# A change to a kernel

A Trainium2 kernel in Tile. Each change is traced through the code before it is run; then its result is given, and at the end why.

## The inputs

From the reference program:

~~~python
D_MODEL = 1024
BATCH = 1
SEQ = 256
DEPTH = 2
D_MIX = D_MODEL
HEAD_DIM = 64
A_HEADS = 6
A_DIM = A_HEADS * HEAD_DIM
IDX_HEADS = 4
IDX_DIM = 64
TOPK_MAX = 256
Q_BLOCK = 128
B_HEADS = 6
B_DK = 64
B_DV = 64
B_DIM = B_HEADS * B_DV
HGRN_CHUNK = 64
C_GROUPS = 4
C_DIM = D_MIX - A_DIM - B_DIM
C_GROUP_DIM = C_DIM // C_GROUPS
C_CHUNK = 128
ROPE_THETA = 10000.0
F_DENSE = 2816
N_EXPERTS = 8
TOP_K = 2
F_EXPERT = 3584
N_DENSE = (DEPTH + 1) // 2
N_MOE = DEPTH // 2
EPS = 1e-6
IN_WIDTHS = (A_DIM, HEAD_DIM, HEAD_DIM, IDX_HEADS * IDX_DIM, IDX_DIM, IDX_HEADS, B_HEADS * B_DK, B_HEADS * B_DK, B_HEADS * B_DV, B_HEADS * B_DV, 2 * C_DIM)
IN_DIM = sum(IN_WIDTHS)
kernel_name = "hybrid_dsa_hgrn2_gmlp_moe_block"
_drawn_inputs = setup_inputs
def setup_inputs(seed: int = 0) -> dict:
    key = jax.random.key(seed)
    ks = jax.random.split(key, 24)
    nrm = lambda k, shape, s: jax.random.normal(k, shape, jnp.float32) * s
    x = nrm(ks[0], (BATCH, SEQ, D_MODEL), 1.0)
    c = nrm(ks[1], (BATCH, D_MODEL), 1.0)
    offsets = jax.random.randint(ks[2], (BATCH, 1), 0, 4096, dtype=jnp.int32)
    positions = offsets + jnp.arange(SEQ, dtype=jnp.int32)[None, :]
    return {
        "x": x,
        "c": c,
        "positions": positions,
        "w_ada": nrm(ks[3], (DEPTH, D_MODEL, 6 * D_MODEL), 0.5 * D_MODEL ** -0.5),
        "b_ada": nrm(ks[4], (DEPTH, 6 * D_MODEL), 0.02),
        "g_norm_mix": 1.0 + nrm(ks[5], (DEPTH, D_MODEL), 0.02),
        "g_norm_ffn": 1.0 + nrm(ks[6], (DEPTH, D_MODEL), 0.02),
        "w_in": nrm(ks[7], (DEPTH, D_MODEL, IN_DIM), D_MODEL ** -0.5),
        "w_out": nrm(ks[8], (DEPTH, D_MIX, D_MODEL), D_MIX ** -0.5),
        "hgrn_lb_logits": nrm(ks[9], (DEPTH, B_HEADS * B_DK), 0.5),
        "hgrn_out_norm": 1.0 + nrm(ks[10], (DEPTH, B_DV), 0.02),
        "gmlp_vnorm_g": 1.0 + nrm(ks[11], (DEPTH, C_DIM), 0.02),
        "gmlp_vnorm_b": nrm(ks[12], (DEPTH, C_DIM), 0.02),
        "gmlp_w_s": nrm(ks[13], (DEPTH, C_GROUPS, C_CHUNK, C_CHUNK), C_CHUNK ** -0.5),
        "gmlp_b_s": 1.0 + nrm(ks[14], (DEPTH, C_GROUPS, C_CHUNK), 0.02),
        "ffn_w_gate": nrm(ks[15], (N_DENSE, D_MODEL, F_DENSE), D_MODEL ** -0.5),
        "ffn_w_up": nrm(ks[16], (N_DENSE, D_MODEL, F_DENSE), D_MODEL ** -0.5),
        "ffn_w_down": nrm(ks[17], (N_DENSE, F_DENSE, D_MODEL), F_DENSE ** -0.5),
        "moe_w_router": nrm(ks[18], (N_MOE, D_MODEL, N_EXPERTS), D_MODEL ** -0.5),
        "moe_w_gate": nrm(ks[19], (N_MOE, N_EXPERTS, D_MODEL, F_EXPERT), D_MODEL ** -0.5),
        "moe_w_up": nrm(ks[20], (N_MOE, N_EXPERTS, D_MODEL, F_EXPERT), D_MODEL ** -0.5),
        "moe_w_down": nrm(ks[21], (N_MOE, N_EXPERTS, F_EXPERT, D_MODEL), F_EXPERT ** -0.5),
        "g_final": 1.0 + nrm(ks[22], (D_MODEL,), 0.02),
    }
def setup_inputs(seed=0):
    import zlib
    import numpy as np
    out = dict(_drawn_inputs(seed))
    spreads = {}
    factors = {'g_norm_mix': 3.318,
     'g_norm_ffn': 3.084,
     'hgrn_out_norm': 7.275,
     'gmlp_vnorm_g': 8.0,
     'gmlp_vnorm_b': 23.982,
     'gmlp_b_s': 8.0,
     'g_final': 8.046}
    for name, (base, spread) in spreads.items():
        noise = np.random.default_rng([zlib.crc32(name.encode()), seed]).standard_normal(out[name].shape)
        drawn = base * np.exp(spread * noise) if base else spread * noise
        out[name] = __import__('jax').numpy.asarray(drawn.astype(out[name].dtype))
    for name, factor in factors.items():
        out[name] = (out[name] * factor).astype(out[name].dtype)
    return out
~~~

## The kernel

This version passes the check below. Parts that the changes do not touch are left out, as marked.

~~~python
import math
from contextlib import ExitStack
import concourse.bass as bass
import concourse.tile as tile
from concourse import mybir
from concourse._compat import with_exitstack
F32 = mybir.dt.float32
F32R = mybir.dt.float32r
BF16 = mybir.dt.bfloat16
I32 = mybir.dt.int32
U32 = mybir.dt.uint32
AF = mybir.ActivationFunctionType
OP = mybir.AluOpType
AX = mybir.AxisListType
PSUM = bass.MemoryType.PSUM
P = 128
S = 256
D = 1024
KC = D // P
NL = 2
F_DENSE = 2816
F_EXP = 3584
NE = 8
NTOP = 64
EPS = 1e-6
LEVELS = (64, 32, 16, 8, 4, 2, 1)
FINE = LEVELS[2:]
G_BF, G_BG, G_BQ, G_IQ, G_TB, G_AQ, G_CU, G_CV = range(8)
WARM = 4
GROUPS = "bf bg bq iq tb aq cu cv".split()
C_ID, C_TRI, C_ONE, C_IOTA = (P * i for i in range(4))
C_MEAN = 4 * P
C_I8 = C_MEAN + 1
C_HALF = C_I8 + NE
C_FRQ = C_HALF + 1
C_SGN = C_FRQ + 1
C_RHO = C_SGN + 1
C_W = C_RHO + NE
F_SW32, F_SW64, F_INV, F_TRIL = (P * i for i in range(4))
F_RST = 4 * P
F_BLK = F_RST + S
F_W = F_BLK + 2
NEG = -1.0e30
ORDER = ["bf bg bq iq ada ada tb ada aq cu cv ada", "bf iq bq tb aq cu bg cv"]
AHEAD = 3
ADA1 = 11
PRIORITY = {"hgrn": 60}
CYCLE = "raw hold late1 raw raw late2 raw sp0 sp1 sp2".split()
CAP = 96
TURNS = [7, 6, 0, 5, 1, 4, 2, 3]
PARTS = [(1, 64, 0), (2, 32, 64)]
NEXT = 4
SENT = -3.0e38
MAGIC = 12582912.0
TWO_PI_A = 6.28125
TWO_PI_B = 0.0019350051879882812
TWO_PI_C = 2.0 * math.pi - TWO_PI_A - TWO_PI_B
@with_exitstack
def trunk(ctx: ExitStack, tc: tile.TileContext, I, out):
    nc = tc.nc
    V, A, G, T = nc.vector, nc.scalar, nc.gpsimd, nc.tensor
    base = ctx.enter_context(tc.tile_pool(name="base", bufs=1))
    rawp = ctx.enter_context(tc.tile_pool(name="rawp", bufs=4))
    hold = ctx.enter_context(tc.tile_pool(name="hold", bufs=1))
    tiny = ctx.enter_context(tc.tile_pool(name="tiny", bufs=2))
    front = ctx.enter_context(ExitStack())
    wp = front.enter_context(tc.tile_pool(name="wp", bufs=4))
    fbase = front.enter_context(tc.tile_pool(name="fbase", bufs=1))
    fp = front.enter_context(tc.tile_pool(name="fp", bufs=1))
    sml = front.enter_context(tc.tile_pool(name="sml", bufs=2))
    ps = ctx.enter_context(tc.tile_pool(name="ps", bufs=1, space=PSUM))
    def ph(name, w=512):
        return ps.tile([P, 512], F32, tag="ph", name=name, bufs=2)[:, :w]
    def pt(name, w=512):
        return ps.tile([P, 512], F32, tag="pt", name=name, bufs=2)[:, :w]
    def pb(name, w=512):
        return ps.tile([P, 512], F32, tag="pb", name=name, bufs=3)[:, :w]
    def pc(name, w=512):
        return ps.tile([P, 512], F32, tag="pc", name=name, bufs=1)[:, :w]
    late1 = hold.tile([P, 4096], F32, tag="late1", name="late1")
    late2 = hold.tile([P, 4096], F32, tag="late2", name="late2")
    def three(t, i, n=3):
        return t[:, i * S:(i + n) * S].rearrange("p (a s) -> p a s", a=n)
# ... lines 84 to 87 left out
    R_ = three(late2, 0, 6)
# ... lines 89 to 91 left out
    def load_raw(src, name, cuts=1):
        n = 1
        for s in src.shape[1:]:
            n *= s
        t = rawp.tile([P, 4096], F32, tag="raw", name=name)
        v = t[:, :n]
        if len(src.shape) == 3:
            src = src.rearrange("p k n -> p (k n)")
        n //= cuts
        for i in range(cuts):
            nc.sync.dma_start(v[:, i * n:(i + 1) * n], src[:, i * n:(i + 1) * n])
        return v
    def late(ins):
        tc.keep_in_program_order(ins)
    def split(v, name, pin=False):
        n = v.shape[1]
        hi = wp.tile([P, 1024], F32R, tag="whi", name="h_" + name)[:, :n]
        lo = wp.tile([P, 1024], F32R, tag="wlo", name="l_" + name)[:, :n]
        A.copy(hi, v)
        x = V.tensor_tensor(lo, v, hi.bitcast(F32), op=OP.subtract)
        if pin:
            late(x)
        return hi, lo
    def mm3(o, a, b, first, last):
        T.matmul(o, a[0], b[0], start=first, stop=False)
        T.matmul(o, a[1], b[0], start=False, stop=False)
        T.matmul(o, a[0], b[1], start=False, stop=last)
    condb = fbase.tile([P, D], F32, name="condb")
    nc.sync.dma_start(condb, I["c"].to_broadcast([P, D]))
    bada = fbase.tile([P, NL, 48], F32, name="bada")
    A.dma_start(bada, I["b_ada"])
    gn = base.tile([P, 2 * NL + 1, KC], F32, name="gn")
    A.dma_start(gn, I["gn"])
    cst = base.tile([P, C_W], F32, name="cst")
    G.dma_start(cst, I["cst"])
    csf = fbase.tile([P, F_W], F32, name="csf")
    xT = base.tile([P, KC, S], F32, name="xT")
    A.dma_start(xT, I["xT"])
    posi = fp.tile([P, S], I32, tag="rz", name="posi", bufs=2)
    G.dma_start(posi, I["pos"].to_broadcast([P, S]))
    lbl = fbase.tile([P, NL, 3], F32, name="lbl")
    G.dma_start(lbl, I["lbl"])
    lmask = fbase.tile([P, len(FINE), 64], I32, name="lmask")
    gv = fbase.tile([P, NL, 2, 2], F32, name="gv")
    onorm = fbase.tile([P, NL], F32, name="onorm")
    wr = fbase.tile([P, KC, NE], F32, name="wr")
    ident = cst[:, C_ID:C_ID + P]
    ones = cst[:, C_ONE:C_ONE + P]
    iota = cst[:, C_IOTA:C_IOTA + P]
    def rsqrt(x, n, name, pool=tiny):
        a = pool.tile([P, n], F32, tag=f"rs_a{n}", name="rsa" + name)
        y = pool.tile([P, n], F32, tag=f"rs_y{n}", name="rsy" + name)
        V.tensor_scalar(a, x, EPS, None, op0=OP.add)
        G.tensor_tensor(y, a, cst[:, C_HALF:C_HALF + 1].to_broadcast([P, n]), op=OP.pow)
        return y
    A.activation(condb, condb, AF.Silu)
    mods = [[(base if l else fbase).tile([P, KC], F32, name=f"mod{l}_{i}") for i in range(6)] for l in range(NL)]
    def ada(l, j):
        w = load_raw(I["w_ada"][l, j], f"ada{l}_{j}", 4 if l == 0 and j < 4 else 1)
        i, c = j // 2, 4 * (j % 2)
        m = mods[l][i]
        for q in range(4):
            sc = w[:, q * D:(q + 1) * D]
            V.tensor_tensor_reduce(sc, sc, condb, scale=1.0, scalar=0.0,
                                   op0=OP.mult, op1=OP.add, accum_out=m[:, c + q:c + q + 1])
        V.tensor_tensor(m[:, c:c + 4], m[:, c:c + 4], bada[:, l, 4 * j:4 * j + 4], op=OP.add)
    def ada_steps(l, j):
# ... lines 159 to 162 left out
        for q in range(4):
            sc = w[:, q * D:(q + 1) * D]
            x = V.tensor_tensor_reduce(sc, sc, condb, scale=1.0, scalar=0.0,
                                       op0=OP.mult, op1=OP.add, accum_out=m[:, c + q:c + q + 1])
            late(x)
            if q < 3:
                yield
        V.tensor_tensor(m[:, c:c + 4], m[:, c:c + 4], bada[:, l, 4 * j:4 * j + 4], op=OP.add)
    def mod(l, i):
        return mods[l][i]
    class Norm:
        def __init__(self, name, bank=pc, tmp=None, direct=False):
            self.name, self.n, self.bank, self.route, self.direct = name, 0, bank, None, direct
            self.tmp = tmp or (lambda k: sml.tile([P, S], F32, tag="sq", name=f"sq{name}{k}", bufs=2))
        def mean(self, v, first, last):
            for t in range(2):
                T.matmul(self.acc[:, t:t + 1], v[:, t * P:(t + 1) * P], cst[:, C_MEAN:C_MEAN + 1],
                         start=first and t == 0, stop=last, skip_group_check=True)
        def square(self, k):
# ... lines 182 to 184 left out
            if first and not self.direct:
                s_ = self.sum = sml.tile([P, S], F32, tag="sqs", name="sqs" + self.name, bufs=1)
            else:
                s_ = self.tmp(k)
            A.activation(s_, xT[:, k], AF.Square)
            if self.direct:
                self.mean(s_, first, last)
# ... lines 192 to 199 left out
            self.n += 1
        def rsqrt(self):
            return rsqrt(self.acc[:, 0:2], 2, self.name)
        def factor(self):
            y = self.rsqrt()
            rb = pb("rb" + self.name, S)
            for t in range(2):
                T.matmul(rb[:, t * P:(t + 1) * P], y[:, t:t + 1].to_broadcast([P, P]), ident, start=True, stop=True)
            return rb
    def norm_mod(norm, gain, sc, sh, name):
        rb = norm.factor()
        tc.no_sync_barrier()
        am = sml.tile([P, KC], F32, tag="am", name="am" + name)
        V.scalar_tensor_tensor(am, sc, 1.0, gain, op0=OP.add, op1=OP.mult)
        both = hold.tile([P, 2, KC, S], F32R, tag="hold", name="h" + name)
        hi, lo = both[:, 0], both[:, 1]
        for k in range(KC):
            v = R_[:, k] if k < 6 else fp.tile([P, S], F32, tag="score", name=f"nv{name}{k}", bufs=2)
            V.scalar_tensor_tensor(v, xT[:, k], am[:, k:k + 1], rb, op0=OP.mult, op1=OP.mult)
            A.activation(hi[:, k], v, AF.Identity, bias=sh[:, k:k + 1])
            V.scalar_tensor_tensor(lo[:, k], v, sh[:, k:k + 1], hi[:, k].bitcast(F32),
                                   op0=OP.add, op1=OP.subtract)
        return hi, lo
    def rope_tables():
        ct = cos_
        st = fp.tile([P, S], F32, name="sinT")
        ang = sml.tile([P, S], F32, tag="sq", name="ang", bufs=2)
        n = sml.tile([P, S], F32, tag="sq", name="angn", bufs=2)
# ... lines 228 to 230 left out
        V.tensor_scalar(n, n, MAGIC, None, op0=OP.subtract)
# ... lines 232 to 235 left out
        V.tensor_scalar(st, st, cst[:, C_SGN:C_SGN + 1], None, op0=OP.mult)
        A.activation(ct, ang, AF.Sin, scale=0.5)
        V.tensor_tensor(ct, ct, ct, op=OP.mult)
        V.tensor_scalar(ct, ct, -2.0, 1.0, op0=OP.mult, op1=OP.add)
        return ct, st
    lbs = fbase.tile([P, NL, 2, 3], F32, name="lbs")
    def lower_bounds():
        e = sml.tile([P, NL, 3], F32, tag="lbe", name="lbe")
        m = sml.tile([P, 3], F32, tag="lbm", name="lbm")
# ... lines 245 to 252 left out
        c1 = sml.tile([P, 3], F32, tag="lbc", name="lbc")
# ... lines 254 to 260 left out
    def tick(n=1):
        for _ in range(n):
            for g in list(side):
                with tc.high_priority(offset=PRIORITY.get(g.__name__, 0)):
                    done = next(g, g) is g
                if done:
                    side.remove(g)
    def drain():
        while side:
            tick()
    early = {}
    def first_piece(w, ncol, name):
        early[name] = split(w[:, :D // ncol * ncol], f"{name}0")
    def pieces(w, ncol, name):
        kk = D // ncol
        for k in range(KC):
            if k % kk == 0:
                if k:
                    tick()
                piece = early.pop(name, None) or split(w[:, k * ncol:min(k + kk, KC) * ncol], f"{name}{k}")
            yield tuple(x[:, (k % kk) * ncol:(k % kk + 1) * ncol] for x in piece)
        tick()
# ... lines 283 to 301 left out
    def proj_tok(w, h, ncol, name, put):
        os = [pb(f"{name}p{t}", ncol) for t in range(2)]
        for k, wk in enumerate(pieces(w, ncol, name)):
            for t, o in enumerate(os):
                mm3(o, tuple(x[:, k, t * P:(t + 1) * P] for x in h), wk, k == 0, k == KC - 1)
        for t, o in enumerate(os):
            put(t, o)
    def gmlp_bias(l, gbs, gw):
        G.tensor_tensor(gw, gw, csf[:, F_TRIL:F_TRIL + P].unsqueeze(1).to_broadcast([P, 4, P]), op=OP.mult)
        yield
        o = pc(f"gs{l}", S)
        for g in range(4):
            T.matmul(o[64 * (g % 2):64 * (g % 2) + 64, P * (g // 2):P * (g // 2) + P], ones[:, :64], gw[:, g],
                     start=True, stop=True)
        for c in range(2):
            V.scalar_tensor_tensor(gbs[:, c], o[:, c * P:(c + 1) * P], gv[:, l, 1, c:c + 1], gbs[:, c],
                                   op0=OP.mult, op1=OP.add)
    def gmlp(l, uT, vt, gbs, gw):
        bn = sml.tile([P, 2, 6], F32, tag="bn", name=f"bn{l}")
        mv = sml.tile([P, 2, 2], F32, tag="mv", name=f"mv{l}")
# ... lines 322 to 330 left out
        for g2 in range(2):
# ... lines 332 to 337 left out
            m = fp.tile([P, S], F32, tag="rz", name=f"gx{l}_{g2}", bufs=2)
# ... lines 339 to 343 left out
    def hgrn(l, qz, kkT, lf, at, vtok, sg, done):
# ... lines 345 to 360 left out
        V.tensor_tensor(bk, b, bk, op=OP.subtract)
        def factors(w):
            nb = 768 // (2 * w)
            X = hx_[LEVELS.index(w) % 2]
            Z = fp.tile([P, 3, 2, 2, 64], F32, tag=("sig", "hZ")[LEVELS.index(w) % 2], name=f"hZ{l}_{w}")
            v4 = lambda t: t.rearrange("p a (n h w) -> p (a n) h w", h=2, w=w)
            b4, x4 = v4(b), v4(X)
            ref = b4[:, :, 0, w - 1:w].to_broadcast([P, nb, w])
            V.tensor_tensor(x4[:, :, 0], ref, v4(bk)[:, :, 0], op=OP.subtract)
            V.tensor_tensor(x4[:, :, 1], b4[:, :, 1], ref, op=OP.subtract)
            A.activation(X, X, AF.Exp)
            mult_z(Z, X, w)
            return X, Z
        def mult_z(Z, X, w):
            for e in range(2):
                V.tensor_tensor(Z[:, :, :, e].rearrange("p a t (n w) -> p a t n w", w=w),
                                X.rearrange("p a (t n h w) -> p a t n h w", t=2, h=2, w=w)[:, :, :, :, 1],
                                qz[:, :, e].rearrange("p a (t n h w) -> p a t n h w", t=2, h=2, w=w)[:, :, :, :, 1],
                                op=OP.mult)
        def products(w, XZ):
            X, Z = XZ
# ... lines 382 to 397 left out
        XZ = None
        for li, w in enumerate(LEVELS):
# ... lines 400 to 402 left out
            XZ = nx
# ... lines 404 to 409 left out
        Z = fp.tile([P, 3, 2, P], F32, tag="hZ", name=f"hZ{l}_x")
        V.tensor_tensor(Z, n[:, :, P:].unsqueeze(2).to_broadcast([P, 3, 2, P]), qz[:, :, :, P:], op=OP.mult)
        yield
        ax = fp.tile([P, 3, 2, P], F32, tag="kkT", name=f"ax{l}")
# ... lines 414 to 425 left out
        for hp in range(3):
# ... lines 427 to 434 left out
            sq = sml.tile([P, S], F32, tag="sq", name=f"hsq{l}_{hp}", bufs=2)
# ... lines 436 to 449 left out
    def topk(l, R, kB, iws, bias):
        scores = {}
        for t in (1, 0):
            n = (t + 1) * P
            tq = slice(t * P, t * P + P)
            rel = fp.tile([P, 4, S], F32, tag="pT", name=f"rel{l}_{t}")[:, :, :n]
# ... lines 456 to 474 left out
        def round_(t, r):
            m8 = sml.tile([P, 8], F32, tag=f"m8{t}", name=f"m8_{l}{t}{r}")
            V.max(m8, scores[t])
            V.match_replace(scores[t], m8, scores[t], SENT)
        def close(t):
            sc = scores[t]
            V.tensor_scalar(sc, sc, -2.0e38, NEG, op0=OP.is_gt, op1=OP.mult)
            tq = slice(t * P, t * P + P)
            V.tensor_tensor(sc[:, tq], sc[:, tq], csf[:, F_INV:F_INV + P], op=OP.add)
            chosen.add((l, t))
# ... lines 485 to 491 left out
    def attend(l, t, R, kB, vtok, bias, oa):
# ... lines 493 to 498 left out
        else:
            both = fp.tile([P, 2, 6, P], F32, tag="pT", name=f"at{l}_{t}")
            lg, pT = both[:, 0], both[:, 1:2]
        mx = sml.tile([P, 6], F32, tag="mx", name=f"mx{l}_{t}")
        sm = sml.tile([P, 6], F32, tag="sm", name=f"sm{l}_{t}")
# ... lines 504 to 520 left out
        if t:
            pT = fp.tile([P, 2, 6, P], F32, tag="pT", name=f"pT{l}_{t}")
# ... lines 523 to 538 left out
    def w_in(l, g):
        return load_raw(I[f"w_in{g}"][l], f"win{l}_{g}")
    def ahead(l):
        gs = [n for n in ORDER[l].split() if n != "ada"][:AHEAD]
        for n in gs:
            win[l, GROUPS.index(n)] = w_in(l, GROUPS.index(n))
        first_piece(win[l, GROUPS.index(gs[0])], 384, f"{gs[0]}{l}")
    def mixers(l, h, adas, norm, nxt):
        vt = fp.tile([P, 2, S], F32, tag="vt", name=f"vt{l}")
        uT = fp.tile([P, 2, S], F32, tag="uT", name=f"uT{l}")
        gbs = fp.tile([P, 2, P], F32, tag="gbs", name=f"gbs{l}")
# ... lines 550 to 552 left out
        gw = fp.tile([P, 4, P], F32, tag="gw", name=f"gw{l}")
        G.dma_start(gw, I["gw"][l])
        side.append(gmlp_bias(l, gbs, gw))
        def W(g):
            return win.pop((l, g), None) or w_in(l, g)
        sig = fp.tile([P, 3, S], F32, tag="sig", name=f"sig{l}")
        kkT = fp.tile([P, 3, S], F32, tag="kkT", name=f"kkT{l}")
        if l == 0:
            neg = hb_
        sg = fp.tile([P, 3, S], F32, tag="sg", name=f"sg{l}")
# ... lines 563 to 565 left out
        at = fp.tile([P, 2, 6, P], F32, tag="at", name=f"at{l}")
        R = R_
        kB = kB_
        vb = vb_
        avt = fp.tile([P, 2, 64], F32, tag="avt", name=f"avt{l}")
        iws = sml.tile([P, 2, 4], F32, tag="iws", name=f"iws{l}")
        bias = [fp.tile([P, S], F32, tag="score", name=f"sc{l}_{t}", bufs=2) for t in range(2)]
# ... lines 573 to 575 left out
        def more():
            if adas:
                ada(l, adas.pop(0))
        def put_bf(c, o):
            lb, om = lbs[:, l, 0, c:c + 1], lbs[:, l, 1, c:c + 1]
            A.activation(sig[:, c], o, AF.Sigmoid)
            A.activation(kkT[:, c], o, AF.Sigmoid, scale=-1.0)
            if l == 0:
                V.tensor_scalar(neg[:, c], o, 41.4465316, 0.0, op0=OP.add, op1=OP.min)
            A.activation(sig[:, c], sig[:, c], AF.Identity, scale=om, bias=lb)
            V.tensor_scalar(sig[:, c], sig[:, c], 1.0e-18, None, op0=OP.max)
            V.tensor_scalar(kkT[:, c], kkT[:, c], om, 1.0e-18, op0=OP.mult, op1=OP.max)
        def rope(c, o):
            z = fp.tile([P, S], F32, tag="rz", name=f"rz{l}_{c}", bufs=2)
            A.copy(z, o)
            sw = pt(f"rsw{l}_{c}", S)
            T.matmul(sw, csf[:, F_SW32:F_SW32 + P], z, start=True, stop=True)
            G.tensor_tensor(z, z, ct, op=OP.mult)
            V.tensor_tensor(R[:, c], sw, st, op=OP.mult)
            G.tensor_tensor(R[:, c], z, R[:, c], op=OP.add)
        def put_tok(t, o):
            A.copy(vb[:, t], o[:, :384])
            V.tensor_copy(avt[:, t], o[:, 384:448])
            V.tensor_scalar(iws[:, t], o[:, 448:452], 0.0625, None, op0=OP.mult)
        def put_q(c, o):
            for e in range(2):
                rows = slice(64 * e, 64 * e + 64)
                A.copy(qz[rows, c, e], o[rows])
        def do_bf():
            proj_feat(W(G_BF), h, 384, f"bf{l}", put_bf, l == 1)
        def do_bg():
            proj_feat(W(G_BG), h, 384, f"bg{l}", lambda c, o: A.activation(sg[:, c], o, AF.Silu))
            gated.add(("gate", l))
        def do_bq():
            A.preload_act_table_set("natural_log_exp_and_others")
            A.activation(sig, sig, AF.Ln)
            if l == 0:
                V.tensor_tensor(sig, sig, neg, op=OP.add)
            proj_feat(W(G_BQ), h, 384, f"bq{l}", put_q)
            side.append(hgrn(l, qz, kkT, sig, at, vb, sg, obs.append))
        def do_iq():
            proj_feat(W(G_IQ), h, 384, f"iq{l}", lambda c, o: rope(3 + c, o))
            o = pt(f"ksw{l}", S)
            T.matmul(o, csf[:, F_SW64:F_SW64 + P], R[:, 5], start=True, stop=True)
            A.copy(kB, o)
        def do_tb():
            proj_tok(W(G_TB), h, 452, f"tb{l}", put_tok)
            gated.add(("tok", l))
            side.append(topk(l, R, kB, iws, bias))
        def do_aq():
            proj_feat(W(G_AQ), h, 384, f"aq{l}", rope)
            oa = fp.tile([P, 3, S], F32, tag="oa", name=f"oa{l}")
            oas.append(oa)
            for t in (0, 1):
                side.append(attend(l, t, R, kB, avt, bias, oa))
        def do_cu():
            proj_feat(W(G_CU), h, 256, f"cu{l}", lambda c, o: A.activation(uT[:, c], o, AF.Gelu))
        def do_cv():
            proj_tok(W(G_CV), h, 256, f"cv{l}", lambda t, o: A.activation(vt[:, t], o, AF.Gelu))
            side.append(gmlp(l, uT, vt, gbs, gw))
# ... lines 636 to 645 left out
        def parts(ks, src, tags):
            p = [fp.tile([P, len(ks), S], F32R, tag=t, name=f"m{t}{l}") for t in tags]
            A.copy(p[0], src)
            V.tensor_tensor(p[1], src, p[0].bitcast(F32), op=OP.subtract)
            for i, k in enumerate(ks):
                mix[k] = tuple(x[:, i] for x in p)
        turns = (((3, 4, 5), lambda: obs[0], ("at", "kkT"), lambda: obs),
                 ((6, 7), lambda: uT, ("gw", "vt"), lambda: ("mlp", l) in gated))
        def out_steps(turns):
            for ks, src, tags, ready in turns:
                while not ready():
                    yield
                parts(ks, src(), tags)
                for k in ks:
                    accumulate(l, acc, mix[k], w, k)
                    yield
# ... lines 662 to 686 left out
    def accumulate(l, acc, mix, w, k):
        i = (3, 4, 5, 6, 7).index(k)
        x = split(w[i // 4][:, (i % 4) * D:(i % 4 + 1) * D], f"wok{k}", True)
        l_first = not acc
        if l_first:
            acc.extend(bank(f"wo{l}_{i}") for i, bank in enumerate((pb, pb, pb, pc)))
        for m in range(KC):
            o = acc[m % 4][:, (m // 4) * S:(m // 4) * S + S]
            sl = slice(m * P, m * P + P)
            T.matmul(o, x[0][:, sl], mix[0], start=l_first and m < 4, stop=False, skip_group_check=True)
            T.matmul(o, x[1][:, sl], mix[0], start=False, stop=False, skip_group_check=True)
            T.matmul(o, x[0][:, sl], mix[1], start=False, stop=False, skip_group_check=True)
    def add_gated(k, o, gate):
        V.scalar_tensor_tensor(xT[:, k], o, gate[:, k:k + 1], xT[:, k], op0=OP.mult, op1=OP.add)
    ffn = {}
    def w_ffn(f):
        ffn[f] = load_raw(I["ffn"][f], f"ffn{f}")
        if f == 0:
            early["f0_0"] = split(ffn[f][:, :D], "f0_0")
    def dense_ffn(h, gate, adas, norm, nxt):
        acc = [(ph, ph, pt, pt)[i](f"fa{i}") for i in range(4)]
        nf = F_DENSE // P
        def up(f):
# ... lines 710 to 728 left out
            a = fp.tile([P, S], F32, tag="rz", name=f"fact{f}", bufs=2)
            A.activation(a, pp[0], AF.Silu)
            V.tensor_tensor(a, a, pp[1], op=OP.mult)
            ah = fp.tile([P, S], F32R, tag="score", name=f"fah{f}", bufs=2)
            al = sml.tile([P, S], F32R, tag="sq", name=f"fal{f}", bufs=2)
# ... lines 734 to 736 left out
        def down(f, w, ah, al):
            dn = split(w[:, 2 * D:3 * D], f"f{f}_2")
            for m in range(KC):
                o = acc[m % 4][:, (m // 4) * S:(m // 4) * S + S]
                sl = slice(m * P, m * P + P)
                first = f == 0 and m < 4
                T.matmul(o, dn[0][:, sl], ah, start=first, stop=False, skip_group_check=True)
                T.matmul(o, dn[1][:, sl], ah, start=False, stop=False, skip_group_check=True)
                T.matmul(o, dn[0][:, sl], al, start=False, stop=f == nf - 1, skip_group_check=True)
# ... lines 746 to 760 left out
    def to_tokens(k):
        f, q = divmod(k, 4)
        if k == 0:
            rt["v"] = [fp.tile([P, 6, S], F32, tag="pT", name="xg0"), fp.tile([P, 2, S], F32, tag="oa", name="xg1")]
            rt["tok"] = {}
        if q == 0:
            for t in range(2):
                rt["tok"][f, t] = ((ph, pt), (pt, pb))[f][t](f"ht{t}{f}")
        v = rt["v"][k // 6][:, k % 6]
        A.activation(v, xT[:, k], AF.Copy, scale=rt["am"][:, k:k + 1])
        for t in range(2):
            T.transpose(rt["tok"][f, t][:, q * P:(q + 1) * P], v[:, t * P:(t + 1) * P], ident)
    def first_moe(norm):
        am = rt["am"] = base.tile([P, KC], F32, name="amr")
        V.scalar_tensor_tensor(am, mod(1, 4), 1.0, gn[:, 3], op0=OP.add, op1=OP.mult)
        o = pt("rsh", NE)
        v = fbase.tile([P, KC, NE], F32, name="rshk")
        V.tensor_tensor(v, wr, mod(1, 3).unsqueeze(2).to_broadcast([P, KC, NE]), op=OP.mult)
        u = fbase.tile([P, NE], F32, name="rshs")
        V.tensor_reduce(u, v.rearrange("p k e -> p e k"), axis=AX.X, op=OP.add)
        T.matmul(o, ones, u, start=True, stop=True)
        sh = rt["shift"] = base.tile([P, NE], F32, name="rshift")
        V.tensor_copy(sh, o)
        norm.route = sml.tile([P, KC, NE], F32, name="rw", bufs=1)
        V.tensor_tensor(norm.route, wr, am.unsqueeze(2).to_broadcast([P, KC, NE]), op=OP.mult)
    def ahead_moe():
        early["w"] = load_raw(I["mg"][0, 0], "mg0_0")
    def moe(norm):
        NB = F_EXP // 512
        mst = ctx.enter_context(ExitStack())
        mp = mst.enter_context(tc.tile_pool(name="mp", bufs=1, reuse_waits="tile"))
        loads = []
        def load(src, name, cuts=1):
            tag = CYCLE[len(loads) % len(CYCLE)]
            loads.append(name)
            pool = rawp if tag == "raw" else mp if tag[:2] == "sp" else hold
            t = pool.tile([P, 4096], F32, tag=tag, name=name)
            if len(src.shape) == 3:
                src = src.rearrange("p k n -> p (k n)")
            n = 4096 // cuts
            for i in range(cuts):
                nc.sync.dma_start(t[:, i * n:(i + 1) * n], src[:, i * n:(i + 1) * n])
            return t
        weights, turn = {}, [0]
        last = [(NE - 1, NB - 1, n) for n in "gud"] + [(NE - 1, NB - 2, "d")]
        def block(e, fb, n):
            if (e, fb, n) in weights:
                return weights.pop((e, fb, n))
            src = I["m" + n]
            src = src[bass.ds(turn[e], 1), fb].rearrange("e p k n -> (e p) k n") if e else src[0, fb]
            return load(src, f"m{n}{e}_{fb}", 4 if (e, fb, n) in last else 1)
# ... lines 812 to 815 left out
        g5m = mp.tile([P, 512], F32, name="g5m")
        g5x = mp.tile([P, S], F32, name="g5x")
        grow = mp.tile([P, D], F32, name="grow")
        nc.sync.dma_start(grow, I["grow"].to_broadcast([P, D]))
        xtok = mp.tile([P, 2, D], F32, name="xtok")
        def rows(o, col, order, w, held=False):
            n = len(order)
            for j in range(n):
                k = order[j] * w // P
                ps_ = slice(j * P // n, (j + 1) * P // n)
                for i in range(w // P):
                    x = T.matmul(o[ps_, i * P:(i + 1) * P], col[:, k:k + 1].to_broadcast([P, P // n]), ident,
                                 start=True, stop=True, skip_group_check=True)
                    if held:
                        late(x)
                    k += 1
# ... lines 832 to 836 left out
        for _ in range(WARM):
            T.matmul(g5b[:, S:S + P], ident, ident, start=True, stop=True)
        y = norm.rsqrt()
        lgs = mp.tile([P, 2, NE], F32, name="lgs")
        for t in range(2):
# ... lines 842 to 844 left out
        def select(at, e, n, name):
            s = mp.tile([P, 2, P], F32, tag="sel", name="sel" + name, bufs=2)[:, :, :n]
            for t in range(2):
                V.tensor_scalar(s[:, t], iota[:, :n], at[:, t, e:e + 1], None, op0=OP.is_equal)
            return s
        mask = mp.tile([P, 2, NE], F32, name="mask")
        gate = mp.tile([P, 2, NE], F32, name="gate")
        m8 = mp.tile([P, 2, 8], F32, name="rm8")
        ix = mp.tile([P, 2, 8], U32, name="rix")
        ixf = mp.tile([P, 2, 2], F32, name="rixf")
        wt = mp.tile([P, 2, 2], F32, name="rwt")
        oh = mp.tile([P, 2, NE], F32, name="roh")
        both = mp.tile([P, 2, NE], F32, name="rboth")
# ... lines 858 to 865 left out
        V.tensor_tensor(both, mask, oh, op=OP.add)
# ... lines 867 to 871 left out
        posm = mp.tile([P, 2, NE], F32, name="posm")
        V.tensor_scalar(posm, both, -4096.0, 4096.0, op0=OP.mult, op1=OP.add)
        ht = mp.tile([P, 2, D], F32, name="ht")
        for f in range(2):
            for t in range(2):
                o, sl = rt["tok"][f, t], slice(512 * f, 512 * f + 512)
                if f == 0 or t == 0:
                    A.activation(ht[:, t, sl], o, AF.Copy, scale=y[:, t:t + 1])
                else:
                    V.tensor_scalar(ht[:, t, sl], o, y[:, t:t + 1], None, op0=OP.mult)
        A.copy(g5m, g5)
        A.copy(g5x, g5b[:, :S])
        V.tensor_tensor(posm, posm, pos[:, 0:2], op=OP.add)
        first = select(posm, 0, CAP, "e0")
        more = []
        per = mp.tile([P, 2, 2, NE], F32, name="per")
        many = mp.tile([P, NE], F32, name="many")
        room = mp.tile([P, S], F32, tag="ract", name="perm", bufs=2)
        perm = room[:, :NE * NE].rearrange("p (j e) -> p j e", j=NE)
        pv = room[:, 2 * NE * NE:].rearrange("p (a j e) -> p a j e", a=2, j=NE)
        ints = mp.tile([P, 2 * NE + 1], I32, name="ints")
        def flat(x, i):
            return x.unsqueeze(i).to_broadcast([P, NE, NE])
        def by_turn(out, x):
            V.tensor_tensor(pv, perm.unsqueeze(1).to_broadcast([P, 2, NE, NE]),
                            x.unsqueeze(2).to_broadcast([P, 2, NE, NE]), op=OP.mult)
            V.tensor_reduce(out, pv, axis=AX.X, op=OP.add)
        def turns():
            key, rank = (room[:, (NE + i) * NE:(NE + i + 1) * NE] for i in range(2))
            two = room[:, (NE + 2) * NE:(NE + 4) * NE].rearrange("p (a e) -> p a e", a=2)
            V.scalar_tensor_tensor(key, many, 8.0, i8, op0=OP.mult, op1=OP.subtract)
            V.memset(key[:, 0:1], -1.0e6)
# ... lines 904 to 920 left out
        def registers():
            SP, PE = mybir.EngineType.SP, mybir.EngineType.PE
            for e in range(NE):
                more.append(nc.values_load(ints[0:1, e:e + 1], engines=[PE],
                                           skip_runtime_bounds_check_because="it is only compared"))
                if e:
                    turn.append(nc.values_load(ints[0:1, NE + e:NE + e + 1], engines=[SP], min_val=0, max_val=NE - 1,
                                               skip_runtime_bounds_check_because="it is the number of an expert"))
            more.append(nc.values_load(ints[0:1, 2 * NE:], skip_runtime_bounds_check_because="it is only compared"))
        def row_steps():
            def tokens(t):
                for f in range(2):
                    o = (pc, ph)[f](f"xt{t}{f}")
                    for q in range(4):
                        T.transpose(o[:, q * P:(q + 1) * P], xT[:, 4 * f + q, t * P:(t + 1) * P], ident)
                    (A.copy, V.tensor_copy)[f](xtok[:, t, f * 512:f * 512 + 512], o)
            return [lambda: tokens(0), lambda: tokens(1)]
        def gather4(s, f, name, bank=pc):
            n = s.shape[2]
            o = bank(f"ga{name}_{f}", 4 * n)
            for q in range(4):
                k = 4 * f + q
                for t in range(2):
                    T.matmul(o[:, q * n:(q + 1) * n], ht[:, t, k * P:(k + 1) * P], s[:, t], start=t == 0, stop=t == 1)
            return o.rearrange("p (k s) -> p k s", k=4)
        def gated_sel(at, gate, e, parts, name):
            s = xT[:, 4 + (name[0] == "1")].rearrange("p (t n) -> p t n", t=2)
            for t in range(2):
                c = 0
                for r, n, first in parts:
                    v, i = s[:, t, c:c + r * n], iota[:, first:first + n]
                    if r > 1:
                        v = v.rearrange("p (r n) -> p r n", r=r)
                        i = i.unsqueeze(1).to_broadcast([P, r, n])
                    V.tensor_scalar(v, i, at[:, t, e:e + 1], gate[:, t, e:e + 1], op0=OP.is_equal, op1=OP.mult)
                    c += r * n
            return s
        def scatter_mat(ss, name):
            o = pc("sm" + name, len(ss) * S)
            for i, s in enumerate(ss):
                for t in range(2):
                    T.transpose(o[:, i * S + t * P:i * S + (t + 1) * P], s[:, t], ident)
            o = o.rearrange("p (a s) -> p a s", a=len(ss))
            if name[0] == "o":
                g = xT[:, 6:7]
                A.copy(g, o)
                return g
            g = mp.tile([P, 2, S], F32R, tag="scate", name="scat" + name)
            w = mp.tile([P, 2], F32, tag="slotw", name="slotw" + name, bufs=2)
# ... lines 970 to 972 left out
        def add_tok(t, f, o):
            x = xtok[:, t, f * 512:f * 512 + 512]
            V.tensor_tensor(x, x, o, op=OP.add)
        def scatter(ys, g, t, name):
            for f in range(2):
                o = (pc, ph)[f](f"sc{name}{t}{f}")
                for i in range(2):
                    T.matmul(o, g[:, f, t * P:t * P + P], ys[i][:, f], start=i == 0, stop=i == 1)
                add_tok(t, f, o)
        sels, hgs = {}, {}
        def gather_steps(e):
            def start():
                sels[e] = select(per[:, 0], e, CAP, f"e{e}") if e else first
                hgs[e] = mp.tile([P, KC, CAP], F32, tag="hg", name=f"hg{e}", bufs=2)
            def half(f):
                o = gather4(sels[e], f, f"e{e}", (pc, ph)[f])
                for q in range(4):
                    k = 4 * f + q
                    sh = mod(1, 3)[:, k:k + 1]
                    if q % 2:
                        V.tensor_scalar(hgs[e][:, k], o[:, q], sh, None, op0=OP.add)
                    else:
                        A.activation(hgs[e][:, k], o[:, q], AF.Identity, bias=sh)
            return [start, lambda: half(0), lambda: half(1)]
        def half(w, hg, name, bank):
            o = bank("p" + name, S)
            for k in range(KC):
                for j in range(2):
                    T.matmul(o[64 * j:64 * j + 64], hg[:, k, :64], w[:, k * 512 + j * S:k * 512 + j * S + S],
                             start=k == 0, stop=k == KC - 1, skip_group_check=True)
            return o
        px, dx = pb("px", S), pb("dx", S)
        def rest(wg, wu, hg):
            for k in range(KC):
                for j in range(4):
                    w = (wu, wg)[j // 2]
                    c = k * 512 + (j % 2) * S
                    T.matmul(px[32 * j:32 * j + 32], hg[:, k, 64:CAP], w[:, c:c + S],
                             start=k == 0, stop=k == KC - 1, skip_group_check=True)
        def act(pg, pu, name):
            a = mp.tile([P, S], F32, tag="mact", name="a" + name, bufs=2)
            A.activation(a, pg, AF.Silu)
            V.tensor_tensor(a, a, pu, op=OP.mult)
            return a
        def act_rest(name):
            o = px
            a = mp.tile([P, S], F32, tag="ract", name="ar" + name, bufs=2)[:64]
            A.activation(a, o[64:], AF.Silu)
            V.tensor_tensor(a, a, o[:64], op=OP.mult)
            return a
        def act_t(a, ar, name):
            n = S if ar is None else S + P
            o = pt("t" + name, n)
            if a is not None:
                for c in range(2):
                    T.transpose(o[:, c * P:(c + 1) * P], a[:, c * P:(c + 1) * P], ident)
            if ar is not None:
                for c in range(2):
                    T.transpose(o[:, S + c * 64:S + c * 64 + 64], ar[:, c * P:(c + 1) * P], ident[:64, :64])
            at = mp.tile([P, 384], F32, tag="at", name="at" + name, bufs=2)
            r = slice(0 if a is not None else S, n)
            A.copy(at[:, r], o[:, r])
            return at
        def down(w, fb, at, dn):
            for i in range(4):
                j, c = divmod(i, 2)
                for f in range(2):
                    T.matmul(dn[64 * f:64 * f + 64], at[:, c * P + j * 64:c * P + j * 64 + 64],
                             w[:, i * D + f * 512:i * D + f * 512 + 512], start=fb == 0 and i == 0,
                             stop=fb == NB - 1 and i == 3, skip_group_check=True)
        def down_rest(w, fb, at):
            for i in range(4):
                j, c = divmod(i, 2)
                for q in range(4):
                    T.matmul(dx[32 * q:32 * q + 32], at[:, S + c * 64 + j * 32:S + c * 64 + j * 32 + 32],
                             w[:, i * D + (q + 2) % 4 * S:i * D + (q + 2) % 4 * S + S], start=fb == 0 and i == 0,
                             stop=fb == NB - 1 and i == 3, skip_group_check=True)
        ys = xT[:, 0:4].rearrange("p k s -> p (k s)").rearrange("p (f c) -> p f c", f=2)
        def finish(dn, w):
            hi, lo = (mp.tile([P, 2, 512], F32R, tag="ys" + n, name="ys" + n) for n in "hl")
            for f in range(2):
                r = slice(64 * f, 64 * f + 64)
                V.scalar_tensor_tensor(ys[r, f], dn[r], w[r, f:f + 1], g5m[r], op0=OP.mult, op1=OP.mult)
                for i in range(2):
                    r = slice(64 - 64 * f + 32 * i, 96 - 64 * f + 32 * i)
                    V.scalar_tensor_tensor(ys[r, f, i * S:i * S + S], dx[r], w[r, f:f + 1], g5x[r], op0=OP.mult,
                                           op1=OP.mult)
                A.copy(hi[:, f], ys[:, f])
            for f in range(2):
                V.tensor_tensor(lo[:, f], ys[:, f], hi[:, f].bitcast(F32), op=OP.subtract)
            return hi, lo
        for step in gather_steps(0):
            step()
# ... lines 1066 to 1075 left out
        todo = []
        at = dn = None
        if True:
            for b in range(NE * NB + 1):
                (e, fb), (pe, pf) = divmod(b, NB), divmod(b - 1, NB)
                end = b == NE * NB
                a = None
                if b == 2:
                    for f in range(2):
                        G.memset(ys[64 - 64 * f:128 - 64 * f, f], 0.0)
                if not end:
                    if b == 1:
                        todo += row_steps()
# ... lines 1089 to 1092 left out
                    pg = half(wg, hg, f"g{e}_{fb}", ph)
                    pu = half(wu, hg, f"u{e}_{fb}", pt)
                    a = act(pg, pu, f"{e}_{fb}")
                    if not b:
                        registers()
                if b:
                    if pf == 0:
                        dn = pb(f"dn{pe}")
                    wd = block(pe, pf, "d")
                    down(wd, pf, at, dn)
                    if fb == NEXT:
                        sm = scatter_mat([gated_sel(per[:, 0], per[:, 1], e, p, f"{i}{e}") for i, p in enumerate((PARTS, PARTS[::-1]))], f"e{e}")
                for _ in range(2 if b < NB else 1):
                    if todo:
                        todo.pop(0)()
                at = act_t(a, ar if b else None, f"{b}")
                if not fb or end:
                    if b:
                        with tc.If(more[pe] > 64):
                            down_rest(wd, pf, at)
                    if not end:
                        with tc.If(more[e] > 64):
                            rest(wg, wu, hg)
                else:
                    with tc.If(more[e] > 64):
                        rest(wg, wu, hg)
                        down_rest(wd, pf, at)
                if not end:
                    ar = act_rest(f"{e}_{fb}")
                if b and pf == NB - 1 and not end:
                    y = finish(dn, sm[1])
                    todo = [lambda t=t, y=y, sm=sm[0], n=pe: scatter(y, sm, t, f"e{n}") for t in range(2)] + todo
        order.__exit__(None, None, None)
        rv = more[-1]
        with tc.If(rv > CAP):
            overflow(CAP, select, gather4, gated_sel, scatter_mat, add_tok, rows, posm, gate, mp)
            with tc.If(rv > CAP + P):
                overflow(CAP + P, select, gather4, gated_sel, scatter_mat, add_tok, rows, posm, gate, mp)
        y = finish(dn, sm[1])
        ss = mp.tile([P, 2], F32, name="ss")
        fo = rawp.tile([P, 4096], F32, tag="raw", name="fo")
        for t in range(2):
            scatter(y, sm[0], t, f"e{NE - 1}")
            x, o = xtok[:, t], fo[:, t * D:(t + 1) * D]
            A.activation(o, x, AF.Square, scale=1.0 / 32, accum_out=ss[:, t:t + 1])
            r = rsqrt(ss[:, t:t + 1], 1, f"fin{t}", mp)
            for f in range(2):
                sl = slice(f * 512, f * 512 + 512)
                V.scalar_tensor_tensor(o[:, sl], x[:, sl], r, grow[:, sl], op0=OP.mult, op1=OP.mult)
                nc.sync.dma_start(out[t, :, sl], o[:, sl])
        mst.close()
    def overflow(first, select, gather4, gated_sel, scatter_mat, add_tok, rows, posm, gate, mp):
        pm = mp.tile([P, 2, NE], F32, tag="pmo", name=f"pmo{first}")
        room = mp.tile([P, 4096], F32, tag="sp0", name=f"room{first}")
        V.tensor_scalar(pm, posm, float(-first), None, op0=OP.add)
        g5, hg, y = (room[:, i * D:(i + 1) * D] for i in range(3))
        hg = hg.rearrange("p (k s) -> p k s", k=KC)
        a, at = (room[:, 3 * D + i * 512:3 * D + i * 512 + 512] for i in range(2))
        for f in range(2):
            o = ph(f"g5o{first}_{f}")
            rows(o, mod(1, 5)[:, 4 * f:4 * f + 4], (0,), 512)
            A.copy(g5[:, f * 512:f * 512 + 512], o)
        for e in range(NE):
            n = f"o{first}_{e}"
            s = select(pm, e, P, n)
            for f in range(2):
                o = gather4(s, f, n)
                for q in range(4):
                    k = 4 * f + q
                    A.activation(hg[:, k], o[:, q], AF.Identity, bias=mod(1, 3)[:, k:k + 1])
            sm = scatter_mat([gated_sel(pm, gate, e, [(1, P, 0)], n)], n)
            dn = [bank("dn" + n) for bank in (ph, pt)]
            for fb in range(F_EXP // 512):
                name = f"{n}_{fb}"
                v = []
                for m, src, bank in (("g", I["mg"], ph), ("u", I["mu"], pt)):
                    w = load_raw(src[e, fb], f"m{m}{name}")
                    o = bank(f"p{m}{name}")
                    for k in range(KC):
                        T.matmul(o, hg[:, k], w[:, k * 512:(k + 1) * 512], start=k == 0, stop=k == KC - 1)
                    v.append(o)
                A.activation(a, v[0], AF.Silu)
                V.tensor_tensor(a, a, v[1], op=OP.mult)
                o = pc("t" + name)
                for c in range(4):
                    T.transpose(o[:, c * P:(c + 1) * P], a[:, c * P:(c + 1) * P], ident)
                A.copy(at, o)
                w = load_raw(I["md"][e, fb], f"md{name}")
                for c in range(4):
                    for f in range(2):
                        T.matmul(dn[f], at[:, c * P:(c + 1) * P], w[:, c * D + f * 512:c * D + f * 512 + 512],
                                 start=fb == 0 and c == 0, stop=fb == F_EXP // 512 - 1 and c == 3)
            for f in range(2):
                sl = slice(f * 512, f * 512 + 512)
                V.tensor_tensor(y[:, sl], dn[f], g5[:, sl], op=OP.mult)
            for t in range(2):
                for f in range(2):
                    o = pc(f"sc{n}{t}{f}")
                    T.matmul(o, sm[:, 0, t * P:(t + 1) * P], y[:, f * 512:f * 512 + 512], start=True, stop=True)
                    add_tok(t, f, o)
    ropet["t"] = rope_tables()
# ... lines 1194 to 1202 left out
    for t, n in ((csf, "csf"), (lmask, "lmask"), (gv, "gv"), (onorm, "onorm"), (wr, "wr")):
        nc.sync.dma_start(t, I[n])
    for l in range(NL):
        h = norm_mod(norm, gn[:, l], mod(l, 1), mod(l, 0), f"m{l}")
# ... lines 1207 to 1240 left out
        same = i[:, None] // (2 * w) == t[None] // (2 * w)
        m[:, li] = same & (i[:, None] % (2 * w) < w)
    return c, f, m
def layout(x, c, positions, w_ada, b_ada, g_norm_mix, g_norm_ffn, w_in, w_out, hgrn_lb_logits, hgrn_out_norm,
# ... lines 1245 to 1256 left out
    a["gn"] = ac(g.reshape(2 * NL + 1, KC, P).transpose(2, 0, 1))
    a["grow"] = ac(g_final.reshape(1, D))
    a["lbl"] = ac(hgrn_lb_logits.reshape(NL, 3, P).transpose(2, 0, 1))
    a["onorm"] = ac(np.concatenate([hgrn_out_norm, hgrn_out_norm], 1).T)
# ... lines 1261 to 1280 left out
def kernel(**inputs):
# ... lines 1282 to 1287 left out
    args = {k: nc.dram_tensor(f"in_{k}_dram", v.shape, mybir.dt.from_np(v.dtype), kind="ExternalInput").ap()
            for k, v in arrays.items()}
    out = nc.dram_tensor("out_0_dram", (2, P, D), F32, kind="ExternalOutput").ap()
    with _tile.TileContext(nc, schedule_with_timeline_sim=True) as tc:
        trunk(tc, args, out)
    r = _run(nc, [{f"in_{k}_dram": v for k, v in arrays.items()}], core_ids=[0])
# ... lines 1294 to 1296 left out
~~~

## The check

Each version is built for the chip and then run in the instruction-level simulator with its race detector on. The run must end, and the outputs must be finite and agree with the reference within bounds. A version can fail by a data race, a semaphore race, a deadlock, NaN or inf, wrong values, a read of memory that it has not written, or a refusal by the build. The simulator fills memory that was never written with NaN and refuses most reads of bytes that still belong to an earlier tile. Tile gives a tile its slot at its first write; tiles of one tag take their slots in the order in which the code first writes them, while other ready work may be reordered; a deadlock over slots is found when the kernel is built.

## Change 1, to the kernel above

~~~diff
--- before.py
+++ after.py
@@ -27,6 +27,7 @@
 FINE = LEVELS[2:]
 G_BF, G_BG, G_BQ, G_IQ, G_TB, G_AQ, G_CU, G_CV = range(8)
 WARM = 4
+WARM_END = 6
 GROUPS = "bf bg bq iq tb aq cu cv".split()
 C_ID, C_TRI, C_ONE, C_IOTA = (P * i for i in range(4))
 C_MEAN = 4 * P
@@ -1048,8 +1049,8 @@
                              w[:, i * D + (q + 2) % 4 * S:i * D + (q + 2) % 4 * S + S], start=fb == 0 and i == 0,
                              stop=fb == NB - 1 and i == 3, skip_group_check=True)
         ys = xT[:, 0:4].rearrange("p k s -> p (k s)").rearrange("p (f c) -> p f c", f=2)
-        def finish(dn, w):
-            hi, lo = (mp.tile([P, 2, 512], F32R, tag="ys" + n, name="ys" + n) for n in "hl")
+        def finish(dn, w, room=None):
+            hi, lo = room or (mp.tile([P, 2, 512], F32R, tag="ys" + n, name="ys" + n) for n in "hl")
             for f in range(2):
                 r = slice(64 * f, 64 * f + 64)
                 V.scalar_tensor_tensor(ys[r, f], dn[r], w[r, f:f + 1], g5m[r], op0=OP.mult, op1=OP.mult)
@@ -1123,23 +1124,30 @@
                     y = finish(dn, sm[1])
                     todo = [lambda t=t, y=y, sm=sm[0], n=pe: scatter(y, sm, t, f"e{n}") for t in range(2)] + todo
         order.__exit__(None, None, None)
+        split_, ss = [mp.tile([P, 2, 512], F32R, tag="ys" + n, name="ysl" + n) for n in "hl"], mp.tile([P, 2], F32, name="ss")
+        fo = rawp.tile([P, 4096], F32, tag="raw", name="fo")
+        idle = pt("idle", P)
+        def end(name):
+            for _ in range(WARM_END):
+                T.matmul(idle, ident, ident, start=True, stop=True)
+            y = finish(dn, sm[1], split_)
+            for t in range(2):
+                scatter(y, sm[0], t, f"e{name}")
+                x, o = xtok[:, t], fo[:, t * D:(t + 1) * D]
+                A.activation(o, x, AF.Square, scale=1.0 / 32, accum_out=ss[:, t:t + 1])
+                r = rsqrt(ss[:, t:t + 1], 1, f"{name}{t}", mp)
+                for f in range(2):
+                    sl = slice(f * 512, f * 512 + 512)
+                    V.scalar_tensor_tensor(o[:, sl], x[:, sl], r, grow[:, sl], op0=OP.mult, op1=OP.mult)
+                    nc.sync.dma_start(out[t, :, sl], o[:, sl])
         rv = more[-1]
+        with tc.If(rv < CAP + 1):
+            end("fin")
         with tc.If(rv > CAP):
             overflow(CAP, select, gather4, gated_sel, scatter_mat, add_tok, rows, posm, gate, mp)
             with tc.If(rv > CAP + P):
                 overflow(CAP + P, select, gather4, gated_sel, scatter_mat, add_tok, rows, posm, gate, mp)
-        y = finish(dn, sm[1])
-        ss = mp.tile([P, 2], F32, name="ss")
-        fo = rawp.tile([P, 4096], F32, tag="raw", name="fo")
-        for t in range(2):
-            scatter(y, sm[0], t, f"e{NE - 1}")
-            x, o = xtok[:, t], fo[:, t * D:(t + 1) * D]
-            A.activation(o, x, AF.Square, scale=1.0 / 32, accum_out=ss[:, t:t + 1])
-            r = rsqrt(ss[:, t:t + 1], 1, f"fin{t}", mp)
-            for f in range(2):
-                sl = slice(f * 512, f * 512 + 512)
-                V.scalar_tensor_tensor(o[:, sl], x[:, sl], r, grow[:, sl], op0=OP.mult, op1=OP.mult)
-                nc.sync.dma_start(out[t, :, sl], o[:, sl])
+            end("ovf")
         mst.close()
     def overflow(first, select, gather4, gated_sel, scatter_mat, add_tok, rows, posm, gate, mp):
         pm = mp.tile([P, 2, NE], F32, tag="pmo", name=f"pmo{first}")
~~~

### Trace

1. Hunk by hunk.
 - Hunk 1 adds the constant `WARM_END = 6`, a Python number only.
 - Hunk 2 gives `finish` a third argument `room`. With it, `hi, lo` are the passed tiles in place of fresh `mp` tiles of tags `ysh` and `ysl`.
 - Hunk 3 allocates before the branches: `split_` (two `mp` tiles, tags `ysh`/`ysl`), `ss` (`mp`), `fo` (`rawp`, tag `raw`, 4 bufs) and `idle = pt("idle", P)` (PSUM, tag `pt`, 2 bufs).
 - It moves the tail into `def end(name)`, with six matmuls into `idle` at its head. `end("fin")` is traced under `tc.If(rv < CAP + 1)`, and `end("ovf")` at the end of the body of `tc.If(rv > CAP)`. The unconditional tail is removed.

2. Do the branches cover every count exactly once? `CAP` is 96. The first condition is `rv < 97`, the second `rv > 96`. `rv = more[-1]` is an integer loaded from an I32 tile, so exactly one branch runs. The inner `rv > CAP + P`, 224, precedes `end("ovf")` at the outer level of that If. The output is written once at run time. The removed block carried no explicit waits; its ordering came from Tile's tracking, which follows the same tiles in `end`. Closed by the two conditions.

3. Does a name collide? `end` was a boolean in the loop, `end = b == NE * NB`, used only inside the loop body; the stored lambdas bind `t`, `y`, `sm` and `n`. Rebinding it to a function after the loop harms nothing. `room or (...)` receives a non-empty list, hence true, and unpacks to two tiles. In `finish`, every byte of `hi` is written by `A.copy(hi[:, f], ys[:, f])` for f = 0, 1, and `lo` by the subtract for both f, before `scatter` reads them. Closed.

4. Operands. `T.matmul(idle, ident, ident, start=True, stop=True)` has [128,128] F32 operands in SBUF and a 512-byte row output inside one bank. That is legal: TensorE writes PSUM, and `start=True` overwrites. Nothing reads `idle`, so no unwritten value escapes. `ss[:, t:t + 1]` is written by the Square activation before `rsqrt` reads it, and `o` by that activation and then by the scalar op before the DMA, in each branch. Closed.

5. SBUF slots across the branches. `split_` reuses tags `ysh` and `ysl`. The last earlier user is the tile pair from `finish` for expert 6, read by its scatters. Those stand at the front of `todo` when b = 49 ends, and are popped two at b = 50, so they end before the tail. `overflow` never calls `finish` and its `scatter_mat` names begin with "o", returning `xT[:, 6:7]` before the `scate` tile is made. `split_` staying alive through `overflow` therefore blocks nobody. Some of `scatter_mat` is left out and is not guessed at.

6. `fo` in tag `raw`, 4 bufs. It is first written in `end("fin")` and last used in `end("ovf")`, so it keeps one slot through `overflow`. Each `load_raw` there is read and dropped in turn (g, u, d): three slots remain and one load at a time suffices for progress. No cycle there.

7. Now `idle` in tag `pt`, with `bufs=2`. Its accessors are the six matmuls in `end("fin")` and the six in `end("ovf")`. It is one tile object, made once outside both branches. Tile gives it a slot at its first write, which is in the first If. Its release depends on all accessors, so the slot comes back only after the matmuls of `end("ovf")`, which stand behind both `overflow` calls inside the second If. During `overflow`, then, only one `pt` slot is left. Does `overflow` need more than one?

8. Run `overflow(96)` for e = 0. `dn = [bank("dn" + n) for bank in (ph, pt)]` makes `dn[1]` a `pt` tile, without a slot yet.
 - fb = 0: g takes a `ph` slot, u takes the one free `pt` slot, since `(("g", I["mg"], ph), ("u", I["mu"], pt))`. `V.tensor_tensor(a, a, v[1], op=OP.mult)` reads u, after which that slot is free. The transposes go to `pc`. Then `T.matmul(dn[f], ...)` with f = 1 first writes `dn[1]`, which takes the freed `pt` slot.
 - fb = 1: u's matmuls need a `pt` slot. The two are held by `idle` and by `dn[1]`. `dn[1]` accumulates until `stop=fb == F_EXP // 512 - 1 and c == 3`, that is fb = 6, and is read later by `V.tensor_tensor(y[:, sl], dn[f], g5[:, sl], ...)`. So it cannot be released before fb = 1's u has been computed, because the fb = 1 `down` matmuls consume `at`, which comes from u.
 - `idle` cannot be released before `end("ovf")`, which comes after this whole `overflow`.

9. Could the scheduler escape by reordering? The matmuls into `idle` in `end("ovf")` sit in the same If as `overflow`, but tiles of one tag are first written in code order, and `idle`'s first write is in the earlier If. Could the second group of matmuls, only writes to an already placed tile, move ahead of `overflow`'s matmuls as other ready work? They depend only on `idle` and `ident`, so this is conceivable by data alone.

10. Test that against priorities. The `idle` matmuls are ready once the second If is entered; nothing in the printed lines makes them wait for `overflow`. If the heap picked them whenever everything else was stalled, `idle` would still keep its slot: it is written before the second If and used inside it, so it holds the slot until that If ends. `end("ovf")` follows that If in the code. The nested If follows the first `overflow`. The escape is closed, and the nested `overflow` would meet the same shortage.

11. Did the earlier version have exactly the room? Its `pt` load in `overflow` was u and `dn[1]`, two tiles for two slots, with `act_t`'s `pt` tile already consumed by `A.copy(at[:, r], o[:, r])`. So the budget was full, and one more live tile exceeds it.

12. Other banks. `ph` in `overflow` holds `dn[0]` and g, two of two, with nothing added. `scatter` in `end` uses `pc` and `ph`, free by then. `pb` holds `dn` and `dx`, unchanged: two of three. `rsqrt` in `mp` uses tags `rs_a1` and `rs_y1`, one buffer each, read before the next t reuses them. No second shortage.

13. Weighing. The branch conditions, shapes, first writes and SBUF slots hold. The fault is `idle`: alive from the first If to the last matmuls after `overflow`, it takes one of two `pt` slots while `overflow` needs both. The cycle is among instructions in the built program, independent of `rv` at run time, so the build should meet it before any simulation. The forecast is a deadlock over slots, found when the kernel is built.

Verdict before the run: it deadlocks (chance of passing: 6 in 100).

### Result

The version deadlocked.

~~~text
DeadlockException: Deadlock detected!
Tile selo96_3_13642 (needed by I-13643, InstTensorScalarPtr from kernel.py::849) is waiting for a slot of tag 'sel' of pool 'mp' (bufs=2); all of that tag's slots are held by selo96_1_12980, selo96_2_13311.
Tile puo96_0_1_12739 (needed by I-12740, InstMatmult from kernel.py::1180) is waiting for a slot of tag 'pt' of pool 'ps' (bufs=2); all of that tag's slots are held by dno96_0_12685, idle_12581.
Tile mdo96_0_2_12796 (needed by I-12797, InstDMACopy from kernel.py::103) is waiting for a slot of tag 'raw' of pool 'rawp' (bufs=4); all of that tag's slots are held by fo_12580, mdo96_0_1_12756, muo96_0_1_12737, muo96_0_2_12777.
If the tiles on a line above must be live at the same time, raise bufs= for their tag or give some of them another tag.
  line 1299, in kernel: with _tile.TileContext(nc, schedule_with_timeline_sim=True) as tc:
~~~

## Trying a fix

Step 8 found it: `puo96_0_1_12739` is the expert 0, fb = 1 up product, and the two `pt` slots are held by `dno96_0_12685` and `idle_12581`. The `sel` and `raw` lines are work queued behind it. The repair is to end each `idle` within its own branch.

~~~diff
--- before.py
+++ after.py
@@ -1127,6 +1127,6 @@
         split_, ss = [mp.tile([P, 2, 512], F32R, tag="ys" + n, name="ysl" + n) for n in "hl"], mp.tile([P, 2], F32, name="ss")
         fo = rawp.tile([P, 4096], F32, tag="raw", name="fo")
-        idle = pt("idle", P)
         def end(name):
+            idle = pt("idle" + name, P)
             for _ in range(WARM_END):
                 T.matmul(idle, ident, ident, start=True, stop=True)
~~~

Each call of `end` now has its own `pt` tile, so `idlefin` is released before `overflow` and `idleovf` is first written after it. Both `pt` slots serve `overflow` again. `fo` still leaves three `raw` slots for loads consumed in turn, and no space is added. The remaining risk is a second fault from `split_`, `ss` or `fo` living across both branches, which the build had not reached; it seems small. Chance of passing: 85 in 100.

The patched version deadlocked.

~~~text
DeadlockException: Deadlock detected!
Tile mgo224_0_0_15350 (needed by I-15297, BassTileConditionalBlock from kernel.py::1148) is waiting for a slot of tag 'raw' of pool 'rawp' (bufs=4); only 1 of that tag's slots is held (by fo_12580), but this control-flow block can't start until as many are free as its body uses.
If the tiles on a line above must be live at the same time, raise bufs= for their tag or give some of them another tag.
  line 1299, in kernel: with _tile.TileContext(nc, schedule_with_timeline_sim=True) as tc:
~~~

### A second try, on top of the first

The first fault is gone: no line names `pt` or `idle`. A second fault of the same kind, which it hid, now shows. `fo_12580` is made before both branches, first written in `end("fin")` and last read by the output DMAs of `end("ovf")`, so it holds one of the four `raw` slots throughout. Step 6 took three slots as enough, which holds for loads taken one by one. The nested `with tc.If(rv > CAP + P):` is a block, I-15297, that starts only when as many slots are free as its body uses. Its `overflow` loads through `load_raw`, first `mgo224_0_0_15350`, and evidently needs all four. `end("ovf")` follows the block, so `fo` never leaves. The repair makes `fo` inside `end`, as with `idle`.

~~~diff
--- before.py
+++ after.py
@@ -1126,6 +1126,6 @@
         order.__exit__(None, None, None)
         split_, ss = [mp.tile([P, 2, 512], F32R, tag="ys" + n, name="ysl" + n) for n in "hl"], mp.tile([P, 2], F32, name="ss")
-        fo = rawp.tile([P, 4096], F32, tag="raw", name="fo")
         def end(name):
+            fo = rawp.tile([P, 4096], F32, tag="raw", name="fo" + name)
             idle = pt("idle" + name, P)
             for _ in range(WARM_END):
~~~

`fofin` is released after the first branch's DMAs and `foovf` is first written after the nested block, so all four `raw` slots can be free for it. `split_` and `ss` still span both branches, but no printed line of `overflow` makes tiles of their tags. `dn` and `dx` hold `pb`, which `overflow` does not use. Both copies of `fo` share existing slots and add no space. A further hidden limit of conditional blocks is the remaining risk. Chance of passing: 86 in 100.

The patched version passed the check.

The run confirms that the patched version builds and passes; it was not run on a chip. The patch cures both faults, adds no order by hand and keeps both branches, the early output and the `WARM_END` matmuls. Moving `fo` without `idle` was not run alone. The first forecast counted on "three `raw` slots for loads consumed in turn"; the nested block needs all four free. No other tile made before both branches and still used in them has a tag that the printed lines of `overflow` use.

## Why change 1 failed

Two rules decide the case. A tile's release depends on all its accessors, so a tile used in both branches keeps its slot through everything between them. The second rule is what the message of the first try states, here for a block that uses no `raw` tile made before it: such a control-flow block cannot start until as many slots of the tag are free as its body uses, however few of them are live at one moment.

By the first rule `idle` starved the loop over `fb`, which needs both `pt` slots. By the second `fo` kept the nested `tc.If(rv > CAP + P)` from starting, though single loads could have gone on through three slots.

Before the change there was no `idle`, and `fo` was first written after both `overflow` calls, so nothing of the tail held a slot of either tag during them.

On a chip. The build stops while the instructions are being ordered, so no program exists and nothing reaches a chip.

The trace in hindsight. Step 8 decided the first fault, with the lifetime from step 7. The result settles the doubt of steps 9 and 10: no reordering freed the slot of `idle` during `overflow`.

Steps 6, 12 and 13 missed the second fault. Step 6's "one load at a time suffices for progress" does not hold for the nested block, which needs four free `raw` slots while `fo` leaves three. So "No cycle there", "No second shortage" in step 12 and step 13's claim that the SBUF slots hold are false.

Step 5 is false in "popped two at b = 50": the loop is `for _ in range(2 if b < NB else 1)` with `NB` 7, so one is popped at 50 and one at 51. Both still precede the tail. The verdict of a deadlock stands.

To carry over. When a tail is duplicated into two branches, list each tile made before both and used in both: it holds its slot through everything between. Count that tag's simultaneous tiles in the code between against its `bufs`, and for each conditional block in that code that uses no tile of the tag made before it count all the slots that its body uses, which must be free before it starts.
